# A change to a kernel

A Trainium2 kernel in raw Bass. Each change is traced through the code before it is run; then its result is given, and at the end why.

## The inputs

From the reference program:

~~~python
D_MODEL = 1024
BATCH = 1
SEQ = 512
DEPTH = 2
CHUNK = 64
Q_BLOCK = 128
N_A_LAYERS = DEPTH // 2
N_B_LAYERS = DEPTH - N_A_LAYERS
CONV_WIDTH = 31
D_FF = 4 * D_MODEL
N_HEADS = 8
QK_NOPE_DIM = 128
QK_ROPE_DIM = 64
QK_HEAD_DIM = QK_NOPE_DIM + QK_ROPE_DIM
V_HEAD_DIM = 128
Q_LORA_RANK = 384
KV_LORA_RANK = 256
ROPE_BASE = 10000.0
RMS_EPS = 1e-6
LN_EPS = 1e-5
DEPTH_2 = 1
DN_HEADS = 4
DN_HEAD_DIM = 128
DN_WIDTH = DN_HEADS * DN_HEAD_DIM
DN_QKV_WIDTH = 3 * DN_WIDTH
DN_CONV = 4
DN_CHUNK = 64
SWA_HEADS = 8
SWA_KV_HEADS = 2
SWA_HEAD_DIM = 64
SWA_GROUP = SWA_HEADS // SWA_KV_HEADS
SWA_WIDTH = SWA_HEADS * SWA_HEAD_DIM
SWA_KV_WIDTH = SWA_KV_HEADS * SWA_HEAD_DIM
WINDOW = 128
SWA_BLOCK = 128
REL_BUCKETS = 32
REL_MAX_DIST = 128
N_BRANCHES = 2
D_FF_2 = ((8 * D_MODEL // 3 + 255) // 256) * 256
D_IN = DN_QKV_WIDTH + DN_WIDTH + 2 * DN_HEADS + SWA_WIDTH + 2 * SWA_KV_WIDTH + N_BRANCHES * D_MODEL
EPS = 1e-6
_drawn_inputs = setup_inputs
def setup_inputs(seed=0):
    out = dict(first_inputs(seed))
    for name, value in second_inputs(seed + 1).items():
        if name != "x":
            out[name + "_2"] = value
    return out
def setup_inputs(seed=0):
    import zlib
    import numpy as np
    out = dict(_drawn_inputs(seed))
    spreads = {}
    factors = {'conv_b_pw1': 2.763,
     'conv_ln_b': 2.687,
     'mla_q_norm_g': 3.72,
     'attn_norm_2': 8.0,
     'dn_out_norm_2': 8.0,
     'swa_q_norm_2': 8.0,
     'swa_k_norm_2': 8.0,
     'swa_sinks_2': 200.0,
     'rel_bias_2': 23.291,
     'ffn_norm_2': 7.877}
    for name, (base, spread) in spreads.items():
        noise = np.random.default_rng([zlib.crc32(name.encode()), seed]).standard_normal(out[name].shape)
        drawn = base * np.exp(spread * noise) if base else spread * noise
        out[name] = __import__('jax').numpy.asarray(drawn.astype(out[name].dtype))
    for name, factor in factors.items():
        out[name] = (out[name] * factor).astype(out[name].dtype)
    return out
~~~

## The kernel

This version passes the check below. Parts that the changes do not touch are left out, as marked.

~~~python
import math
from contextlib import ExitStack
import concourse.bass as bass
from concourse import mybir
from concourse.alu_op_type import AluOpType as ALU
F32 = mybir.dt.float32
F32R = mybir.dt.float32r
ACT = mybir.ActivationFunctionType
AX_X = mybir.AxisListType.X
P = 128
SEQ = 512
TT = SEQ // P
# ... lines 13 to 24 left out
DN_H, DN_TAPS, DN_CH = 4, 4, 64
# ... lines 26 to 60 left out
START, WIDTH = {}, []
# ... lines 62 to 67 left out
    START[_name] = len(WIDTH)
# ... lines 69 to 73 left out
LAST = (START["ffn_0"] - 1, START["latent"] - 1, START["ffn_1"] - 1, START["sk"] - 1, START["ffn_2"] - 1)
BY_DVE = {c + i for c in LAST for i in range(3)} | {START["latent"] + 2, START["uq"], START["ffn_2"] + 2}
# ... lines 76 to 78 left out
for _i, (_name, _n, _r) in enumerate(STAGES):
# ... lines 80 to 100 left out
def build(nc, A, out):
    ctx = ExitStack()
    with ctx:
        def sb(name, shape, dt=F32):
            return ctx.enter_context(nc.sbuf_tensor(name, shape, dt))
        def sem(name):
            return ctx.enter_context(nc.semaphore(name))
# ... lines 108 to 111 left out
        xh = sb("xh", [P, DT, SEQ], F32R)
        xl = sb("xl", [P, DT, SEQ], F32R)
        hh = sb("hh", [P, DT, SEQ], F32R)
        hl = sb("hl", [P, DT, SEQ], F32R)
        Y = sb("Y", [P, DT, SEQ])
        Z = sb("Z", [P, 16, SEQ])
        E = sb("E", [P, 6, SEQ])
        SQ = sb("SQ", [P, 2, SEQ])
# ... lines 120 to 124 left out
        ps = ctx.enter_context(nc.psum_tensor("ps", [P, 8, SEQ], F32))
# ... lines 126 to 146 left out
        V = Z[:, 8:16, :].rearrange("p (t a) n -> p t (a n)", t=TT)
# ... lines 148 to 166 left out
        soft_sum, cum_exp = ps[:, STAT, 64:80], ps[:, STAT, 128:144]
        def by_head(t):
            return t.rearrange("p (h n) -> p h n", n=P)
# ... lines 170 to 176 stand in the diff
        def by_chunk(t):
            return t.rearrange("p (h e c) -> p h e c", h=DN_H, e=2)
        state_wq = tuple(t.rearrange("p a n -> p (a n)") for t in (NT[:, 0:2, :], Y[:, 0:2, :]))
# ... lines 180 to 188 left out
        def out_tile(t):
            return Z[:, 0:DN_H, tile_cols(t)]
        def k_rev(t):
            return Z[:, DN_H:2 * DN_H, tile_cols(t)]
# ... lines 193 to 197 left out
        sq_half = SQ[:, :, :].rearrange("p a (h n) -> p (a h) n", n=HALF)
# ... lines 199 to 203 left out
        WS, STATE, OUT_TURN = 4, 5, 4
# ... lines 205 to 209 left out
        raw_loaded = [sem("raw_loaded_even"), sem("raw_loaded_odd")]
        hi_ready, lo_ready, chunk_done = sem("hi_ready"), sem("lo_ready"), sem("chunk_done")
        pair_free = [sem("pair_free_even"), sem("pair_free_odd")]
        ones_loaded, vecs_loaded, onehot_loaded = sem("ones_loaded"), sem("vecs_loaded"), sem("onehot_loaded")
        consts_loaded, x_loaded = sem("consts_loaded"), [sem(f"x_loaded_{i}") for i in range(DT // 2)]
        eps_ready, pads_zeroed, y_zeroed = sem("eps_ready"), sem("pads_zeroed"), sem("y_zeroed")
        dve_step, act_step = sem("dve_step"), sem("act_step")
        post_sq, post_added, evac_half, half_done, post_summed, post_root, scaled, resid_half = map(
            sem, ("post_sq", "post_added", "evac_half", "half_done", "post_summed", "post_root", "scaled",
                  "resid_half"))
        pre_hi, pre_lo, q_hi, q_lo, pre_sq, pre_added, pre_summed, pre_root = map(
            sem, ("pre_hi", "pre_lo", "q_hi", "q_lo", "pre_sq", "pre_added", "pre_summed", "pre_root"))
        squares_ready, squares_summed = sem("squares_ready"), sem("squares_summed")
        root_ready, root_read = sem("root_ready"), sem("root_read")
        split_hi, split_done = sem("split_hi"), sem("split_done")
        first_hi, first_lo, squares_added = sem("first_hi"), sem("first_lo"), sem("squares_added")
        out_hi, out_lo = sem("out_hi"), sem("out_lo")
        gate_ready, taps_done, conv_ready = sem("gate_ready"), sem("taps_done"), sem("conv_ready")
        diag_ready, pe_taps_done, products_scaled, products_added = map(
            sem, ("diag_ready", "pe_taps_done", "products_scaled", "products_added"))
        shift_summed, shift_ready, tile_shifted, products_shifted, rest_summed, rest_squared, var_ready, centred = map(
            sem, ("shift_summed", "shift_ready", "tile_shifted", "products_shifted", "rest_summed", "rest_squared", "var_ready",
                  "centred"))
        mean_ready, rest_centred = sem("mean_ready"), sem("rest_centred")
        hidden_sq, hidden_hi, hidden_ready = map(sem, ("hidden_sq", "hidden_hi", "hidden_ready"))
        out_stored = sem("out_stored")
        tables_loaded, rows_loaded = sem("tables_loaded"), sem("rows_loaded")
        rel_summed, rel_copied, rel_stored, bias_loaded, rel_ones = map(
            sem, ("rel_summed", "rel_copied", "rel_stored", "bias_loaded", "rel_ones"))
        rotated, roped = sem("rotated"), sem("roped")
        scores_ready, max_ready, probs_ready, probs_scaled, probs_turned, probs_back, pv_done = map(
            sem, ("scores_ready", "max_ready", "probs_ready", "probs_scaled", "probs_turned", "probs_back",
                  "pv_done"))
        slot_done, slot_free, z_free, dn_sq, dn_summed, dn_root, dn_normed = map(
            sem, ("slot_done", "slot_free", "z_free", "dn_sq", "dn_summed", "dn_root", "dn_normed"))
        ba_ready, softplus_in, softplus_out, decay_ready, decay_summed, decay_exps, beta_exp_ready = map(
            sem, ("ba_ready", "softplus_in", "softplus_out", "decay_ready", "decay_summed", "decay_exps",
                  "beta_exp_ready"))
        dn_taps_done, dn_silu_ready = sem("dn_taps_done"), sem("dn_silu_ready")
        spread_ready, rows_summed, products_ready, tokens_turned = map(
            sem, ("spread_ready", "rows_summed", "products_ready", "tokens_turned"))
        row_exp_ready, diffs_ready, decays_ready, a_ready, qk_ready, qe_ready, tok_ready = map(
            sem, ("row_exp_ready", "diffs_ready", "decays_ready", "a_ready", "qk_ready", "qe_ready", "tok_ready"))
        a_turned, at_ready, w_ready, w_copied, u_ready, u_copied = map(
            sem, ("a_turned", "at_ready", "w_ready", "w_copied", "u_ready", "u_copied"))
        level_p, level_m, level_q, level_x, level_turned, level_t, level_last, level_done = map(
# ... lines 256 to 261 stand in the diff
            sem, ("gated_ready", "merged_ready", "side_gate", "side_clamped", "side_gated", "branch_stored",
                  "branch_loaded"))
        block = ctx.enter_context(nc.Block())
        def tap(k, j, h=0):
# ... lines 266 to 284 left out
        def pre_norms(i):
            first = (("ffn_pre", 0, xh, xl), ("kv_in", 0, xh, xl), ("ffn_pre", DT, xh, xl), ("attn_norm", 0, hh, hl),
                     ("ffn_norm", 0, xh, xl))[i]
            sets = [(first, pre_hi, pre_lo, 2 * DT * i)]
            if i == FFN0:
                sets.append((("mix_pre", DT, hh, hl), q_hi, q_lo, 0))
# ... lines 291 to 295 left out
        def gate_and_value(c):
            banks = ps[:, pair(c):pair(c) + 2, :]
            if c < START["ffn_2"] + 2:
                return banks[:, :, 0:HALF], banks[:, :, HALF:SEQ]
            return banks[:, 0:1, :], banks[:, 1:2, :]
        def in_form(c, t):
            return t.rearrange("p (a n) -> p a n", n=HALF if c < START["ffn_2"] + 2 else SEQ)
        def gated_blocks():
            c0, k0 = START["ffn_2"], 0
# ... lines 305 to 308 left out
        def _(sp):
            def load(c, h=0):
                p, w = c % 2, WIDTH[c]
                if c >= 2:
                    sp.wait_ge(lo_ready, h * 2 + (c - 1))
# ... lines 314 to 317 left out
                sp.dma_start(dst, src).then_inc(raw_loaded[p], 16)
            n = CONST_COLS["ones"][1]
            for j in range(0, DT, 2):
                sp.dma_start(resid[:, j:j + 2, :], A["x"][:, j:j + 2, :]).then_inc(x_loaded[j // 2], 16)
            sp.wait_ge(x_loaded[1], 16)
            sp.dma_start(K[:, 0:n], A["consts"][:, 0:n]).then_inc(ones_loaded, 16)
            sp.dma_start(PV[:, :], A["vecs"]).then_inc(vecs_loaded, 16)
            load(0)
            load(1)
            sp.dma_start(K[:, n:N_CONST], A["consts"][:, n:N_CONST]).then_inc(consts_loaded, 16)
            sp.dma_start(small[0:BUCKETS, COLS["rel"][0]:COLS["rel"][1]], A["rel_bias"]).then_inc(rows_loaded, 16)
            for n in ("a_log", "dt_bias", "sinks"):
                sp.dma_start(cols(n), A[n].partition_broadcast(P)).then_inc(rows_loaded, 16)
            sp.dma_start(Z[:, 13:16, :], A["tables"]).then_inc(tables_loaded, 16)
            for c, n in runs(2, N_CHUNK, (START["pw2"] + 2, START["ffn_1"] + 4)
                              + tuple(range(START["ffn_0"] + 4, START["ffn_0"] + 5 + SW_H)) + tuple(range(START["side"] + 4, START["side"] + 13))):
                if START["side"] + 4 <= c < START["side"] + 12:
                    j = c - START["side"] - 4
                    emptied(sp, START["side"] + j)
                    sp.dma_start(branch_scratch.ap()[j], RS[:, :]).then_inc(branch_stored, 16)
# ... lines 338 to 344 stand in the diff
                if c == START["pw2"] + 2:
                    sp.wait_ge(conv_ready, DT)
                    sp.dma_start(onehot, A["onehot"]).then_inc(onehot_loaded, 16)
                if START["ffn_0"] + 4 <= c < START["ffn_0"] + 4 + SW_H:
                    sp.wait_ge(rel_copied, 1)
                    i = c - START["ffn_0"] - 4
                    sp.dma_start(rel_scratch.ap()[i:i + 1], rel_rows[i:i + 1, :].unsqueeze(1).to_broadcast(
                        [1, P, RELW])).then_inc(rel_stored, 16)
                if c == START["ffn_1"] + 4:
                    sp.wait_ge(rel_stored, 16 * SW_H)
                    sp.wait_ge(resid_half, DT * (MIX1 + 1))
                    for h in range(SW_H):
                        src = bass.AP(rel_scratch, h * P * RELW + P - 1, [[RELW - 1, P], [1, 2 * P]])
                        sp.dma_start(bias[:, h, :], src).then_inc(bias_loaded, 16)
                if n > 3:
                    with sp.Fori(0, n // 2) as h:
# ... lines 361 to 367 left out
            for m in range(4):
                emptied(sp, N_CHUNK - 4 + m)
                sp.dma_start(out[:, 2 * m:2 * m + 2, :], resid[:, 2 * m:2 * m + 2, :]).then_inc(out_stored, 16)
            sp.wait_ge(out_stored, 64)
        @block.gpsimd
        def _(pool):
# ... lines 374 to 380 left out
            def add_products(j, h=0):
                for i in range(1, POOL_TAPS):
# ... lines 383 to 385 left out
                    pool.tensor_tensor(pool_sum[j % 2], product[0] if i == 1 else pool_sum[j % 2], product[i],
                                       ALU.add).then_inc(products_added, 1)
# ... lines 388 to 413 left out
            def out_rest():
                c = START["w_out"]
                p = c % 2
                pool.wait_ge(out_hi, 1)
                pool.wait_ge(chunk_done, c - 1)
                pool.tensor_tensor(wlo[:, p, 0:CW // 2], wraw[:, p, 0:CW // 2], whi[:, p, 0:CW // 2],
                                   ALU.subtract).then_inc(out_lo, 1)
# ... lines 421 to 428 stand in the diff
                    out_rest()
                    continue
                if n > 3:
                    with pool.Fori(0, n // 2) as h:
                        rest(c, h)
                        rest(c + 1, h)
                    if n % 2:
                        rest(c + n - 1)
# ... lines 437 to 442 stand in the diff
            def step(ins):
                steps[0] += 1
                ins.then_inc(act_step, 1)
# ... lines 446 to 455 left out
            def square(stage, src, j=0):
# ... lines 457 to 459 left out
                act.activation(SQ[:, at % 2, :], src, ACT.Square).then_inc(squares_ready, 1)
# ... lines 461 to 478 left out
            def boundary(i):
# ... lines 480 to 502 left out
                for m in range(2):
# ... lines 504 to 508 left out
                    for n in range(2):
                        act.activation(SQ[:, n, :], Y[:, 2 * m + n, :], ACT.Square).then_inc(post_sq, 1)
# ... lines 511 to 709 left out
            def attend(n_keys, scale, group, dst):
                def back(it):
# ... lines 712 to 715 left out
                    act.activation(SQ[:, it % 2, 0:nk], ps[:, TURN[it % 2], 0:nk], ACT.Copy).then_inc(probs_back, 1)
# ... lines 717 to 781 left out
            def unit_back(u):
# ... lines 783 to 785 left out
                act.activation(unit_halves(SQ[:, u % 2, :], u), unit_halves(ps[:, UNIT_TURN, :], u),
# ... lines 787 to 837 left out
                if 2 <= s < 10:
                    dn_square_of(s - 2)
            z_copy(SLOTS - 1)
# ... lines 841 to 850 stand in the diff
                step(ins)
                sums = cols("ba")[:, DN_H * t:DN_H * (t + 1)]
                step(act.activation(sums, sums, ACT.Ln, scale=1.0 / P, bias=eps_rms))
                step(act.activation(sums, sums, ACT.Exp, scale=-0.5))
                for h in range(DN_H):
                    ins = act.activation(out_tile(t)[:, h, :], out_tile(t)[:, h, :], ACT.Copy,
# ... lines 857 to 863 left out
            def level_copy(t, lv):
                for g in range(2):
                    act.wait_ge(level_turned, 8 * t + 2 * lv + g - 1)
                    act.activation(inverse[g][:, HALF:SEQ], ps[:, LEVEL_Q[g], HALF:SEQ], ACT.Copy).then_inc(level_t, 1)
            for t in range(TT):
# ... lines 869 to 872 left out
                act.activation(row_exp, ps[:, ROWS, :], ACT.Exp).then_inc(row_exp_ready, 1)
                head(START["side"] + 2 * t + 1)
                act.wait_ge(diffs_ready, t + 1)
                act.activation(a_mat, a_mat, ACT.Exp, scale=-1.0)
                act.activation(qk[par], qk[par], ACT.Exp).then_inc(decays_ready, 1)
                act.wait_ge(tokens_turned, t + 1)
                for h in range(DN_H):
                    k, hp = DN_H * t + h, slice(h * P, (h + 1) * P)
                    act.activation(kbe[:, hp], ps[:, K_TOK, hp], ACT.Copy, scale=col("beta_exp", k))
                    act.activation(k_rev(t)[:, h, :], ps[:, K_TOK, hp], ACT.Copy, scale=col("rev_exp", k))
# ... lines 883 to 893 left out
                head(START["side"] + 2 * t + 2)
# ... lines 895 to 902 left out
                act.activation(vb_u(t), by_head(ps[:, U_BANK, :]), ACT.Copy).then_inc(u_copied, 1)
            head(START["side"] + 2 * TT + 1)
            copy_out(2 * TT - 2)
            copy_out(2 * TT - 1)
            norm_out(TT - 1)
# ... lines 908 to 914 left out
            def out_weights():
                c = START["w_out"]
# ... lines 917 to 927 left out
            for m in range(4):
# ... lines 929 to 935 left out
                act.activation(xh[:, 2 * m:2 * m + 2, :], ps[:, pair(c):pair(c) + 2, :], ACT.Copy).then_inc(merged_hi, 1)
# ... lines 937 to 988 left out
        def _(dve):
# ... lines 990 to 1022 left out
            def boundary(i, full, evacuate):
# ... lines 1024 to 1034 left out
                def add(m, half):
                    dve.wait_ge(scaled, 2 * DT * i + DT * half + 2 * m + 2)
                    r = resid[:, 2 * m:2 * m + 2, TOK[half]]
                    dve.tensor_tensor(r, r, Y[:, 2 * m:2 * m + 2, TOK[half]], ALU.add).then_inc(resid_half, 1)
# ... lines 1039 to 1124 left out
            dve.tensor_tensor(Y[:, 0, :], Y[:, 0, :], Y[:, 1, :], ALU.add).then_inc(squares_added, 1)
# ... lines 1126 to 1137 left out
            def gate(j, h=0):
# ... lines 1139 to 1144 left out
                dve.scalar_tensor_tensor(out=dst, in0=ps[:, 2 * at:2 * at + 1, :], scalar=bias_,
                                         in1=SQ[:, at:at + 1, :], op0=ALU.add, op1=ALU.mult).then_inc(pair_free[at], 1)
            def tap_add(j, h, chain, m, done, taps=DVE_TAPS, shifted_sum=False):
# ... lines 1148 to 1166 left out
                dve.scalar_tensor_tensor(out=NT[:, at:at + 1, :] if last else acc, in0=x, scalar=tap(k, j, h), in1=was,
                                         op0=ALU.mult, op1=ALU.add).then_inc(taps_done, 1)
# ... lines 1169 to 1213 left out
            def centre(j):
                dve.scalar_tensor_tensor(out=Y[:, j, :], in0=ps[:, REST_MEAN, :], scalar=-1.0 / D, in1=Y[:, j, :],
                                         op0=ALU.mult, op1=ALU.add).then_inc(centred, 1)
# ... lines 1217 to 1405 left out
            def unit_begin(u):
# ... lines 1407 to 1409 left out
                step(dve.scalar_tensor_tensor(out=scores, in0=scores, scalar=SW_D ** -0.5,
                                              in1=bias[:, 2 * j:2 * j + 2, 2 * P - unit_keys(u):2 * P],
                                              op0=ALU.mult, op1=ALU.add))
# ... lines 1413 to 1417 left out
            def unit_finish(u):
                dve.wait_ge(probs_ready, UNIT0 + u + 1)
                for h in range(2):
                    ins = dve.tensor_scalar(unit_col("row_sum", u, h), unit_col("row_sum", u, h),
                                            unit_col("sink_exp", u, h), None, ALU.add)
# ... lines 1423 to 1429 left out
            def unit_low(j):
                dve.wait_ge(split_hi, SPLIT0["swa"] + j + 1)
                dve.tensor_tensor(hl[:, 4 + j, :], ps[:, UNIT_OUT, :], hh[:, 4 + j, :],
                                  ALU.subtract).then_inc(split_done, 1)
            def dn_tap(s, back):
# ... lines 1435 to 1437 left out
                if back:
                    dve.wait_ge(dn_taps_done, 3 * s + back)
                    ins = dve.scalar_tensor_tensor(out=dst, in0=src, scalar=w, in1=dst, op0=ALU.mult, op1=ALU.add)
# ... lines 1441 to 1459 left out
            dve.tensor_tensor(by_bank("dt_in"), sv_ba[:, :, :, P + DN_H:P + 2 * DN_H],
                              cols("dt_bias").unsqueeze(1).unsqueeze(1).to_broadcast([P, 2, 2, DN_H]),
                              ALU.add).then_inc(softplus_in, 1)
# ... lines 1463 to 1467 left out
            for s in range(1, SLOTS):
# ... lines 1469 to 1476 left out
                if s == 1:
                    dve.wait_ge(softplus_out, 1)
                    step(dve.scalar_tensor_tensor(out=soft_sum, in0=cols("dt_in"), scalar=0.0, in1=soft_sum,
                                                  op0=ALU.max, op1=ALU.add))
# ... lines 1481 to 1492 left out
            def spread_decay(t):
                k0 = COLS["decay"][0] + DN_H * t
                dve.tensor_copy(by_head(spread), small[:, k0:k0 + DN_H].unsqueeze(2)
# ... lines 1496 to 1499 left out
            dve.wait_ge(dn_normed, 2 * DN_H)
            ident_h = bcast_heads(ident)
            def new_values(n):
# ... lines 1503 to 1508 stand in the diff
            def new_state(n):
                dve.wait_ge(sum_ready, n + 1)
                for h in range(DN_H):
                    hp = slice(h * P, (h + 1) * P)
                    ins = dve.scalar_tensor_tensor(out=state[:, hp], in0=state[:, hp],
# ... lines 1514 to 1519 stand in the diff
                                         op1=ALU.mult).then_inc(qe_ready, 1)
            def chunks_turned(t):
                return t.rearrange("p (e c) -> p e c", e=2)[:, ::-1, :]
# ... lines 1523 to 1529 left out
            def branch_term(j):
                c = START["side"] + j
# ... lines 1532 to 1534 left out
            for t in range(TT):
# ... lines 1536 to 1540 left out
                dve.wait_ge(row_exp_ready, t + 1)
                for h in range(DN_H):
                    hp = slice(h * P, (h + 1) * P)
                    dve.scalar_tensor_tensor(out=a_mat[:, hp], in0=ps[:, ROWS, hp], scalar=col("cum", DN_H * t + h),
                                             in1=const("decay_mask"), op0=ALU.subtract, op1=ALU.add)
                    ins = dve.scalar_tensor_tensor(out=qk[par][:, hp].rearrange("p (e c) -> p e c", e=2),
                                                   in0=chunks_turned(ps[:, ROWS, hp]), scalar=col("cum", DN_H * t + h),
                                                   in1=chunks_turned(const("decay_mask_t")), op0=ALU.subtract, op1=ALU.add)
# ... lines 1549 to 1558 left out
                dve.scalar_tensor_tensor(out=qk[par], in0=ps[:, KQ, :], scalar=float(P) ** -0.5, in1=qk[par],
                                         op0=ALU.mult, op1=ALU.mult).then_inc(qk_ready, 1)
# ... lines 1561 to 1563 left out
                step(dve.tensor_tensor(by_head(level_mask), by_head(a_mat), bcast_heads(const("inv_mask")[:, 0:P]),
# ... lines 1565 to 1569 left out
                step(dve.tensor_tensor(by_head(turn_mask), by_head(ps[:, A_TURN, :]), bcast_heads(const("first_mask_t")),
                                       ALU.mult))
                dve.tensor_tensor(Y[:, 6:8, HALF:SEQ].rearrange("p g (h n) -> p g h n", n=P),
                                  ident.unsqueeze(1).unsqueeze(1).to_broadcast([P, 2, 2, P]),
                                  turn_mask.rearrange("p (g h n) -> p g h n", g=2, n=P), ALU.subtract).then_inc(level_x, 2)
# ... lines 1575 to 1577 left out
                for lv in range(1, 6):
                    mask = const("inv_mask")[:, lv * P:(lv + 1) * P].unsqueeze(1).to_broadcast([P, 2, P])
                    for g in range(2):
                        hs = slice(g * HALF, (g + 1) * HALF)
                        dve.wait_ge(level_p, 10 * t + 2 * lv + g - 1)
                        dve.tensor_tensor(halves(level_mask[:, hs]), halves(ps[:, LEVEL_P[g], 0:HALF]), mask,
                                          ALU.mult).then_inc(level_m, 1)
                    if lv == 5:
                        clamp_gate(2 * t + 1)
                    for g in range(2):
                        if lv < 5:
                            part, done = slice(0, HALF), level_x
                            dve.wait_ge(level_q, 8 * t + 2 * lv + g - 1)
# ... lines 1591 to 1594 left out
                                          ALU.subtract).then_inc(done, 1)
                    if t == 0 and lv < 3:
                        dve.memset(v_new[lv - 1][other_rows(lv - 1), :], 0.0)
                    if t == 0 and lv == 5:
# ... lines 1599 to 1604 stand in the diff
                        decayed_queries(t)
                dve.wait_ge(level_done, 2 * (t + 1))
            branch_term(2 * TT - 1)
# ... lines 1608 to 1613 stand in the diff
                                  ALU.subtract).then_inc(split_done, 1)
            dve.wait_ge(z_ready, 1)
            for i in range(DN_H):
# ... lines 1617 to 1623 left out
            for m in range(4):
# ... lines 1625 to 1630 left out
                dve.tensor_tensor(term, term, branch_pair[m], ALU.add).then_inc(merged_ready, 1)
                dve.wait_ge(merged_hi, m + 1)
                dve.tensor_tensor(xl[:, 2 * m:2 * m + 2, :], term, xh[:, 2 * m:2 * m + 2, :],
                                  ALU.subtract).then_inc(pair_free[p], 1)
            def add_output(c, m):
                multiplied(dve, c)
                r = resid[:, 2 * m:2 * m + 2, :]
                dve.tensor_tensor(r, r, ps[:, pair(c):pair(c) + 2, :], ALU.add).then_inc(pair_free[c % 2], 1)
            def out_boundary():
                last = LAST[OUT]
                (name, at, hi, lo), hi_sem, lo_sem, base = pre_norms(OUT)[0]
                def add_half(m, half):
# ... lines 1643 to 1648 left out
                    dve.tensor_tensor(r, r, half_bank(c, half), ALU.add).then_inc(
# ... lines 1650 to 1668 left out
                for half in range(2):
                    dve.wait_ge(pre_sq, DT * OUT + 4 + 2 * half)
                    for n in (4, 2, 1):
                        ins = dve.tensor_tensor(Z[:, 0:n, TOK[half]], Z[:, 0:n, TOK[half]], Z[:, n:2 * n, TOK[half]],
                                                ALU.add)
# ... lines 1674 to 1678 left out
            for c0, n, k0 in gated_blocks():
                for j in range(n):
# ... lines 1681 to 1686 left out
                    if c == START["ffn_2"]:
# ... lines 1688 to 1691 left out
                    dve.tensor_tensor(in_form(c, hl[:, j, :]), value, in_form(c, hh[:, j, :]),
# ... lines 1693 to 1696 left out
        def _(pe):
            def stats(stage, weights=ones, tiles=None):
# ... lines 1699 to 1702 left out
                for j in tiles:
                    pe.wait_ge(squares_ready, base + j + 1)
                    pe.matmul(ps[:, STAT_BANKS[stage][0], :], weights, SQ[:, (base + j) % 2, :], start=j == 0,
# ... lines 1706 to 1712 left out
            def project(c, hi, lo, h=0, k_tiles=DT, k0=0, need=None, second=None, second_need=None,
                        paired=True, midway=None, hooks={}, start=True, bank=None):
                if start:
                    start_chunk(c, h)
                p = c % 2
                bank = 2 * p if bank is None else bank
                order = ([(n, k) for k in range(k_tiles) for n in range(2)] if need and paired else
                         [(n, k) for n in range(2) for k in range(k_tiles)])
                for n, k in order:
                    if midway and (n, k) == (1, 0):
                        midway()
                    if (n, k) in hooks:
                        hooks[(n, k)]()
                    if n and second:
                        hi, lo = second
                    if need and n == 0:
                        need(k)
                    if second_need and n == 1:
                        second_need(k)
                    w = slice(k * 2 * P + n * P, k * 2 * P + (n + 1) * P)
                    for q, (wt, xt) in enumerate(passes(hi, lo, whi, wlo)):
                        ins = pe.matmul(ps[:, bank + n, :], wt[:, p, w], xt[:, k0 + k, :],
                                        start=k == 0 and q == 0, stop=k == k_tiles - 1 and q == 2)
                ins.then_inc(chunk_done, 1)
# ... lines 1737 to 1846 left out
            def rest_square(j):
                at = SQUARES0["ln"] + j
                pe.wait_ge(squares_ready, at + 1)
                pe.matmul(ps[:, SUMS, :], ones, SQ[:, at % 2, :], start=j == 0, stop=j == DT - 1).then_inc(squares_summed, 1)
# ... lines 1851 to 1870 left out
            def ffn(layer):
                c0 = START[f"ffn_{layer}"]
                def block_of(b, first=0, n=8):
                    for j in range(first, 4):
                        project(c0 + j, xh, xl, b * 4)
                    for j in range(4, n):
                        project(c0 + j, hh, hl, b * 4, need=(lambda k: pe.wait_ge(
# ... lines 1878 to 1907 left out
            for m in range(6):
                project(START["uq"] + m, xh, xl, k_tiles=3, k0=2, need=operand("q") if m == 0 else None,
                        hooks=turns.get(m, {}))
# ... lines 1911 to 2015 left out
            def slot(s, hooks):
# ... lines 2017 to 2031 left out
                for m in range(3 * DT):
                    for at, work in hooks:
# ... lines 2034 to 2036 left out
                    wt, xt = passes(xh, xl, whi, wlo)[m % 3]
# ... lines 2038 to 2041 left out
            project(START["sq"] + 1, hh, hl, hooks={(1, 0): lambda: stats("swa_k0", half_ones),
                                                    (1, 4): lambda: stats("swa_q0", half_ones)})
            project_tokens(START["sv_ba"], DT, P + 8, need=operand("attn2"),
                           hooks={2: lambda: stats("swa_k1", half_ones), 3: lambda: stats("swa_q1", half_ones)})
# ... lines 2046 to 2051 left out
            for s in range(SLOTS):
                def of(work, u):
                    return lambda: work(u)
                hooks = []
                if s == 0:
                    hooks += [(2, lambda: stats("swa_q2", half_ones)), (11, lambda: stats("swa_q3", half_ones)),
                              (12, first_scores), (20, of(unit_scores, 1))]
                if s == 1:
                    hooks += [(6, first_turn), (11, of(unit_values, 0))]
                if s == 2:
                    hooks.append((2, decay_sums))
                if 4 <= s < 12:
                    hooks.append((2, of(dn_stat, s - 4)))
                if s:
                    hooks.append((14 if s == 1 else 11, of(unit_turn, s)))
                    if s + 1 < SLOTS:
                        hooks.append((16 if s == 1 else 14, of(unit_scores, s + 1)))
                    hooks.append((21 if s == 1 else 20, of(unit_values, s)))
                if s == SLOTS - 1:
                    hooks.append((22, of(rows, 0)))
                slot(s, hooks)
# ... lines 2073 to 2076 left out
            def side(n):
                for i in range(side_at[0], side_at[0] + n):
                    j, r = i // 36, i % 36
                    c, p = START["side"] + j, (START["side"] + j) % 2
                    if r < 24:
# ... lines 2082 to 2086 left out
                        hi, lo = xh, xl
                    else:
# ... lines 2089 to 2093 left out
                        hi, lo = hh, hl
# ... lines 2095 to 2102 left out
            def with_state(n):
                e, par = n % 2, n // 2 % 2
                if e == 0:
                    pe.wait_ge(w_copied, n // 2 + 1)
                    pe.wait_ge(qe_ready, n // 2 + 1)
# ... lines 2108 to 2132 stand in the diff
                tok = slice(t * P, (t + 1) * P)
                if t:
                    rows(t)
                    with_state(2 * t - 2)
# ... lines 2137 to 2149 left out
                    pe.wait_ge(u_copied, t)
                for h, hp in heads:
                    ins = pe.transpose(ps[:, V_TOK, hp], Z[:, 2 * DN_H + h, tok], ident)
# ... lines 2153 to 2159 stand in the diff
                    pe.wait_ge(state_ready, 2 * t - 1)
                for h, hp in heads:
                    ins = pe.transpose(ps[:, A_TURN, hp], a_mat[:, hp], ident)
                ins.then_inc(a_turned, 1)
                if t:
# ... lines 2165 to 2171 stand in the diff
                        pe.wait_ge(at_ready, t + 1)
                        pe.wait_ge(tok_ready, t + 1)
                    side(4 if lv in (1, 5) else 5)
                    for g in range(2):
                        pe.wait_ge(level_x, 10 * t + 2 * lv + g - 1)
# ... lines 2177 to 2182 left out
                    for g in range(2):
                        if lv > 1:
                            for i in range(2):
# ... lines 2186 to 2191 stand in the diff
                        if lv > 1:
                            pe.wait_ge(level_t, 8 * t + 2 * lv + g - 3)
                        for i in range(2):
                            hp = slice((2 * g + i) * P, (2 * g + i + 1) * P)
                            ip, up = slice(i * P, (i + 1) * P), slice(HALF + i * P, HALF + (i + 1) * P)
                            if lv < 5:
# ... lines 2198 to 2202 left out
                        ins.then_inc(level_q if lv < 5 else level_last, 1)
                side(6)
# ... lines 2205 to 2214 left out
            def turn_out(h):
                if h == 0:
                    pe.wait_ge(out_scaled, TT)
                    pe.wait_ge(state_ready, 2 * TT)
                for t in range(TT):
                    ins = pe.matmul(ps[:, OUT_TURN + h, tile_cols(t)], out_tile(t)[:, h, :], swap, start=True, stop=True)
# ... lines 2221 to 2228 stand in the diff
            project(c + 3, xh, xl)
            for m in range(4):
                project(START["dn"] + m, hh, hl, k_tiles=4, k0=4, need=operand("dn") if m == 0 else None)
            c = START["w_out"]
# ... lines 2233 to 2239 left out
            project(c, xh, xl, need=out_need, start=False)
            project(c + 1, xh, xl)
            project_half(c + 2, 0, xh, xl)
            project_half(c + 3, 0, xh, xl)
            project_half(c + 2, 1, xh, xl)
            project_half(c + 3, 1, xh, xl)
# ... lines 2246 to 2249 left out
            for half in range(2):
                project_half(c + 4, half, xh, xl, need=lambda k: pe.wait_ge(lo_sem, base + DT * half + k + 1),
                             midway=((0, 6), pre_sums) if half else None)
                project_half(c + 5, half, xh, xl)
            for c0, n, k0 in gated_blocks():
                for j in range(0 if k0 else 2, n):
                    project(c0 + j, xh, xl)
                for m in range(4):
                    project(c0 + n + m, hh, hl, k_tiles=n, need=(lambda k: emptied(pe, c0 + k)) if m == 0 else None)
def pack(inputs):
# ... lines 2260 to 2265 left out
    def beside(*parts):
        return np.concatenate(parts, axis=1)
# ... lines 2268 to 2271 left out
    for name, w, n in (("pw2", a["conv_w_pw2"][0], 4), ("wo", a["mla_w_o"][0], 4), ("w_out", a["w_out_2"][0], 4),
# ... lines 2273 to 2287 left out
    c, w = START["uq"], a["mla_w_uq"][0].reshape(Q_LORA, NH, QKD)
# ... lines 2289 to 2301 left out
    for j in range(DT):
        g = 2824 + D + j * P
        b = a["w_branch_swa_2"][0][:, j * P:(j + 1) * P]
        c = START["side"] + j
# ... lines 2306 to 2310 left out
    c, t0 = START["ffn_2"], 0
# ... lines 2312 to 2381 left out
~~~

## The check

Each version is built for the chip and then run in the instruction-level simulator with its race detector on. The run must end, and the outputs must be finite and agree with the reference within bounds. A version can fail by a data race, a semaphore race, a deadlock, NaN or inf, wrong values, a read of memory that it has not written, or a refusal by the build. The simulator fills memory that was never written with NaN and refuses most reads of bytes that still belong to an earlier tile.

## Change 1, to the kernel above

~~~diff
--- before.py
+++ after.py
@@ -170,7 +170,7 @@
         spread, row_exp, a_mat, a_turn = E[:, 0, :], E[:, 1, :], E[:, 2, :], Y[:, 5, :]
         level_mask = E[:, 0, :]
         qk, kbe = (E[:, 3, :], E[:, 4, :]), E[:, 5, :]
-        state, turn_mask, junk = Y[:, 4, :], SQ[:, 0, :], SQ[:, 1, :]
+        state, turn_mask, both_new, junk = Y[:, 4, :], SQ[:, 0, :], SQ[:, 1, :], hl[:, 0, :]
         v_new = (Y[:, 2, :], Y[:, 3, :])
         def by_quarter(t):
             return t.rearrange("p a n -> p (a n)").rearrange("p (h q c) -> p h q c", h=DN_H, q=4)
@@ -256,6 +256,7 @@
             sem, ("level_p", "level_m", "level_q", "level_x", "level_turned", "level_t", "level_last", "level_done"))
         ws_ready, new_ready, sum_ready, o_ready, o_copied, state_ready, out_scaled, out_turned = map(
             sem, ("ws_ready", "new_ready", "sum_ready", "o_ready", "o_copied", "state_ready", "out_scaled", "out_turned"))
+        new_joined, out_added = sem("new_joined"), sem("out_added")
         merged_hi, gate_scaled, hidden_raw = map(sem, ("merged_hi", "gate_scaled", "hidden_raw"))
         z_ready = sem("z_ready")
         gated_ready, merged_ready, side_gate, side_clamped, side_gated, branch_stored, branch_loaded = map(
@@ -338,7 +339,7 @@
                 if c == START["side"] + 12:
                     sp.wait_ge(branch_stored, 16 * DT)
                     sp.wait_ge(u_copied, TT)
-                    sp.wait_ge(o_copied, 2 * TT)
+                    sp.wait_ge(o_ready, TT)
                     for m in range(DT // 2):
                         sp.dma_start(branch_pair[m], branch_scratch.ap()[2 * m:2 * m + 2].rearrange(
                             "t p n -> p t n")).then_inc(branch_loaded, 16)
@@ -421,8 +422,13 @@
                 pool.wait_ge(hi_ready, c + 1)
                 pool.tensor_tensor(wlo[:, p, CW // 2:CW], wraw[:, p, CW // 2:CW], whi[:, p, CW // 2:CW],
                                    ALU.subtract).then_inc(lo_ready, 1)
+            def join_values(t):
+                pool.wait_ge(new_ready, 2 * t + 2)
+                if t:
+                    pool.wait_ge(o_ready, t)
+                pool.tensor_tensor(both_new, v_new[0], v_new[1], ALU.add).then_inc(new_joined, 1)
             for c, n in runs(DT + 2, N_CHUNK, [c + i for c in LAST for i in (0, 3)] +
-                             [START["uq"] + 1, START["w_out"], START["w_out"] + 1, START["ffn_2"] + 3]):
+                             [START["side"] + i for i in range(2 * TT + 1)] + [START["uq"] + 1, START["w_out"], START["w_out"] + 1, START["ffn_2"] + 3]):
                 if c in BY_DVE:
                     continue
                 if c == START["w_out"]:
@@ -437,6 +443,8 @@
                 else:
                     for k in range(n):
                         rest(c + k)
+                if START["side"] + 2 < c < START["side"] + 2 * TT and (c - START["side"]) % 2:
+                    join_values((c - START["side"]) // 2 - 1)
         @block.scalar
         def _(act):
             steps = [0]
@@ -841,10 +849,10 @@
             unit_output(3)
             def copy_out(n):
                 r = other_rows(n)
-                act.wait_ge(o_ready, n + 1)
+                act.wait_ge(new_ready, n + 1)
                 act.activation(out_tile(n // 2)[r], by_head(ps[r, WS, :]), ACT.Copy).then_inc(o_copied, 1)
             def norm_out(t):
-                act.wait_ge(o_copied, 2 * t + 2)
+                act.wait_ge(out_added, t + 1)
                 for h in range(DN_H):
                     ins = act.activation(junk[:, h * P:(h + 1) * P], out_tile(t)[:, h, :], ACT.Square,
                                          accum_out=col("ba", DN_H * t + h))
@@ -1503,6 +1511,8 @@
                 r = own_rows(n)
                 if n % 2 == 0:
                     dve.wait_ge(u_copied, n // 2 + 1)
+                    if n:
+                        dve.wait_ge(new_joined, n // 2)
                 dve.wait_ge(ws_ready, n + 1)
                 dve.tensor_tensor(by_head(v_new[n % 2][r, :]), vb_u(n // 2)[r], by_head(ps[r, WS, :]),
                                   ALU.subtract).then_inc(new_ready, 1)
@@ -1514,6 +1524,10 @@
                                                    scalar=col("state_decay", n // 2 % 2 * 8 + 2 * h + n % 2),
                                                    in1=ps[:, STATE, hp], op0=ALU.mult, op1=ALU.add)
                 ins.then_inc(state_ready, 1)
+            def add_out(t):
+                dve.wait_ge(o_copied, 2 * t + 2)
+                dve.wait_ge(o_ready, t + 1)
+                dve.tensor_tensor(out_tile(t), out_tile(t), by_head(ps[:, WS, :]), ALU.add).then_inc(out_added, 1)
             def decayed_queries(t):
                 dve.scalar_tensor_tensor(out=state_q[t % 2], in0=out_tile(t),
                                          scalar=float(P) ** -0.5, in1=by_head(row_exp), op0=ALU.mult,
@@ -1599,6 +1613,8 @@
                         dve.memset(state, 0.0)
                     if lv == 1:
                         clamp_gate(2 * t)
+                    if lv == 2 and t:
+                        add_out(t - 1)
                     if lv == 3:
                         branch_term(2 * t)
                     if lv == 4:
@@ -1608,6 +1624,7 @@
             for n in (2 * TT - 2, 2 * TT - 1):
                 new_values(n)
                 new_state(n)
+            add_out(TT - 1)
             def gated_rest(i):
                 dve.wait_ge(split_hi, SPLIT0["dn"] + i + 1)
                 dve.tensor_tensor(hl[:, 4 + i, :], ps[:, OUT_TURN + i, :], hh[:, 4 + i, :],
@@ -2108,25 +2125,28 @@
                 if n:
                     pe.wait_ge(state_ready, n)
                     pe.wait_ge(o_copied, n)
+                if e == 0 and n:
+                    pe.wait_ge(out_added, n // 2)
                 for h, hp in heads:
                     both = state_wq[par][:, (2 * h + e) * P:(2 * h + e + 1) * P]
                     ins = pe.matmul(ps[:, WS, hp], both, state[:, hp], start=h == 0, stop=h == DN_H - 1)
                 ins.then_inc(ws_ready, 1)
-            def chunk_out(n):
-                t = n // 2
-                if n % 2 == 0:
-                    pe.wait_ge(qk_ready, t + 1)
-                    if n:
-                        pe.wait_ge(row_exp_ready, min(t + 2, TT))
-                else:
+            def state_sums(n):
+                if n % 2 == 0 and n:
+                    pe.wait_ge(row_exp_ready, min(n // 2 + 2, TT))
+                elif n % 2:
                     pe.wait_ge(at_ready, min((n + 3) // 2, TT))
                 pe.wait_ge(new_ready, n + 1)
                 for h, hp in heads:
-                    ins = pe.matmul(ps[:, STATE, hp], k_rev(t)[:, h, :], v_new[n % 2][:, hp], start=True, stop=True)
+                    ins = pe.matmul(ps[:, STATE, hp], k_rev(n // 2)[:, h, :], v_new[n % 2][:, hp], start=True, stop=True)
                 ins.then_inc(sum_ready, 1)
+            def tile_out(t, parts):
+                pe.wait_ge(qk_ready, t + 1)
+                pe.wait_ge(o_copied, 2 * t + 2)
                 for h, hp in heads:
-                    ins = pe.matmul(ps[:, WS, hp], qk[t % 2][:, hp], v_new[n % 2][:, hp], start=False,
-                                    stop=h == DN_H - 1, skip_group_check=True)
+                    for i, values in enumerate(parts):
+                        ins = pe.matmul(ps[:, WS, hp], qk[t % 2][:, hp], values[:, hp], start=i == 0,
+                                        stop=i == len(parts) - 1)
                 ins.then_inc(o_ready, 1)
             for t in range(TT):
                 par = t % 2
@@ -2153,7 +2173,7 @@
                 ins.then_inc(tokens_turned, 1)
                 side(6)
                 if t:
-                    chunk_out(2 * t - 2)
+                    state_sums(2 * t - 2)
                 side(6)
                 pe.wait_ge(a_ready, t + 1)
                 if t:
@@ -2165,7 +2185,7 @@
                     with_state(2 * t - 1)
                 side(8)
                 if t:
-                    chunk_out(2 * t - 1)
+                    state_sums(2 * t - 1)
                 pe.wait_ge(qk_ready, t + 1)
                 for lv in range(1, 6):
                     if lv == 1:
@@ -2186,6 +2206,9 @@
                                 ip, up = slice(i * P, (i + 1) * P), slice(HALF + i * P, HALF + (i + 1) * P)
                                 ins = pe.transpose(ps[:, LEVEL_Q[g], up], inverse[g][:, ip], ident)
                             ins.then_inc(level_turned, 1)
+                    if lv == 2 and t:
+                        pe.wait_ge(new_joined, t)
+                        tile_out(t - 1, (both_new,))
                     side(4 if lv in (1, 5) else 5)
                     for g in range(2):
                         pe.wait_ge(level_m, 10 * t + 2 * lv + g - 1)
@@ -2221,8 +2244,8 @@
                 ins.then_inc(out_turned, 1)
             with_state(2 * TT - 2)
             c = START["gate0"]
-            project(c, xh, xl, hooks={(0, 4): lambda: chunk_out(2 * TT - 2), (1, 0): lambda: with_state(2 * TT - 1),
-                                      (1, 4): lambda: chunk_out(2 * TT - 1)})
+            project(c, xh, xl, hooks={(0, 4): lambda: state_sums(2 * TT - 2), (1, 0): lambda: with_state(2 * TT - 1),
+                                      (1, 4): lambda: state_sums(2 * TT - 1), (1, 6): lambda: tile_out(TT - 1, v_new)})
             project(c + 1, xh, xl, hooks={(0, 7): lambda: turn_out(0), (1, 1): lambda: turn_out(1),
                                           (1, 3): lambda: turn_out(2), (1, 5): lambda: turn_out(3)})
             project(c + 2, xh, xl)
~~~

### Trace

1. Hunks in order.
 - `both_new` takes `SQ[:, 1, :]`, and `junk` moves to `hl[:, 0, :]`, which is F32R.
 - Semaphores `new_joined` and `out_added` appear.
 - SP, before loading `side + 12`, waits `o_ready` TT in place of `o_copied` 2·TT.
 - Pool gains `join_values(t)`, its side chunks become runs of one, and the join runs after `rest(c)`.
 - ACT `copy_out(n)` waits `new_ready`, and `norm_out(t)` waits `out_added`.
 - DVE `new_values` waits `new_joined` for even n > 0. `add_out` is added at lv 2 and after the loop.
 - PE `with_state` waits `out_added`. `chunk_out` splits into `state_sums` and `tile_out`. The calls move, including the gate0 hooks.

2. Pool calls. The condition `START["side"] + 2 < c < START["side"] + 2 * TT` with an odd offset gives offsets 3, 5, 7, so t = 0, 1, 2. The breaks `START["side"] + i` for i = 0..8 make each side chunk its own run, so no join is skipped inside a Fori. `new_joined` ends at 3. PE waits 1, 2, 3 for t = 1, 2, 3. DVE waits `n // 2` = 1, 2, 3 for n = 2, 4, 6. The counts agree.

3. Can Pool block the weights that PE needs in order to feed it? `join_values(0)` follows `rest(side+3)`, which needs ACT `head(side + 2*1 + 1)`, early in ACT's iteration 1. It then waits `new_ready` 2. `new_values(1)` needs `ws_ready` 2, from `with_state(1)` in PE's iteration 1. Pool has then supplied up to side+3, and iteration 1 consumes about chunks side+2 and side+3. The next rest, side+4, is for iteration 2. `join_values(1)` needs `new_ready` 4 and `o_ready` 1, the latter from lv 2 of iteration 1. No Pool cycle appears.

4. Buffer `both_new`. Pool overwrites it only after `o_ready` t, that is after `tile_out(t - 1)` has read it, and PE reads it after `new_joined` t. Earlier readers of SQ half 1 are the SWA unit matmuls. They precede `with_state(0)` on PE, and MATMULs complete in program order, so `ws_ready`, then `new_ready` 2, orders Pool behind them. Both operands and the result are SBUF fp32, legal for Pool.

5. Buffer `v_new`. The zero halves come from `dve.memset(v_new[lv - 1][other_rows(lv - 1), :], 0.0)` at t = 0, ahead of `new_ready` 1. `new_values(2)` overwrites `v_new[0]` after `new_joined` 1 and `ws_ready` 3. The latter lies behind `state_sums(0)` on PE. `new_values(3)` on `v_new[1]` inherits the join wait and has `ws_ready` 4. This closes.

6. Bank WS = 4, n = 2t-2 and 2t-1. `with_state(n)` writes. DVE reads own rows and raises `new_ready` n+1. ACT now copies the other rows after `new_ready` n+1, so the two readers do not overlap. `with_state(n+1)` waits `state_ready` n+1 and `o_copied` n+1. `tile_out(t-1)` waits `o_copied` 2t, and `add_out(t-1)` reads after `o_ready` t. The next even `with_state(2t)` waits `out_added` t. First trip n = 0 waits nothing. n = 2 (iteration 2) waits 1, from iteration 1. n = 6, after the loop, waits 3, from iteration 3. No collision.

7. Could a level bank be bank 4? Lv 1 begins with waits on `qk_ready`, `at_ready` and `tok_ready`; some matmul lines are left out. A W or U product in WS after the levels would come behind `level_done`, which DVE signals after its `add_out`.

8. Accumulation flags. In `tile_out` with one part, `start=i == 0` and stop are both true per head. Each start clears the bank's bits, but every head's columns are already final. With `v_new` as two parts, the second matmul directly follows its own start. By the Trainium skill's PSUM page a start clears bits and not data, so earlier heads keep their values. In `with_state` only h == 0 starts, and later heads overwrite clear columns.

9. Arithmetic. Formerly q·S plus qk·v_new[n%2] was taken on other rows. Now q·S is copied and qk·(v0+v1) is added on all rows. This needs qk to be zero between chunks. `const("decay_mask_t")` supplies that; its contents are left out. Its name and the per-chunk `cum` suggest a mask local to one chunk. The other direction is causally masked. Nothing printed contradicts this.

10. Buffer qk. `tile_out(t-1)` reads `qk[(t-1)%2]` at iteration t, lv 2. Its next writer is DVE in iteration t+1 after `row_exp_ready` t+2, behind `rows(t+1)` on PE. This closes. `out_tile(t)` holds q until `decayed_queries(t)`, and `copy_out(2t)` comes behind `qe_ready` through `with_state`.

11. Bank STATE. The even branch drops `qk_ready`, but PE waited `qk_ready` n//2+1 before the levels of the previous iteration. The `row_exp_ready` and `at_ready` waits keep their values: n = 1 gives 2, n = 7 gives min(5, 4) = 4.

12. SP wait. `tile_out(TT-1)` waits `o_copied` 8, so `o_ready` 4 implies the old condition and adds the last reads of `qk` and `v_new`. It is met inside gate0, which is `side + 8`, before the chunk at `side + 12`. No cycle.

13. `junk` in `hl[:, 0, :]`. Among the visible uses of `hl` are `unit_low` and `gated_rest`, which write tiles 4+, `side`, which reads tiles 4+ of `hh, hl`, `project(... hh, hl, k_tiles=4, k0=4)`, and ffn_2's writes much later. The sq readers of hl come before `with_state(0)` on PE. Where `vb_u` and `branch_pair` live is left out, so an overlap there cannot be excluded. Only the fp32 accumulator output matters, and an F32R throwaway output is harmless.

14. ACT order. `norm_out(t-1)` waits `out_added` t. DVE reaches `add_out` after its lv 2 `level_q` waits, which need ACT's `level_copy(t, 1)`. PE's `tile_out` needs `copy_out(2t-1)` before `level_copy(t, 2)`. PE raises lv 2's `level_turned` before `tile_out`, so `level_copy(t, 1)` itself does not block. A `norm_out` placed ahead of `level_copy(t, 1)` would hang. A placement behind it, with the copies early, is free. The deciding lines 883 to 902 are left out.

15. Tail. PE: `state_sums(6)`, `with_state(7)` (waits `o_copied` 7, `state_ready` 7), `state_sums(7)`, `tile_out(3)` (waits `o_copied` 8). ACT: `head(side+9)`, `copy_out(6)`, `copy_out(7)`, `norm_out(3)` on `out_added` 4. DVE: `new_state(7)`, then `add_out(3)`. The chain runs forward. `turn_out(0)` overwrites bank 4 after `out_scaled` TT, behind `add_out(3)`.

16. Weighing. No fault is established by a printed line. The riskiest new access is the write of WS by `tile_out` amid the levels, closed by `pe.wait_ge(o_copied, 2 * t + 2)` before it and `pe.wait_ge(out_added, n // 2)` after it. What remains open is a hang through the hidden place of `norm_out`, ahead of an overlap on `hl[:, 0, :]` and the mask's contents. A pass is forecast with that reserve.

Verdict before the run: it passes the check (chance of passing: 68 in 100).

### Result

The version passed the check. It also gave the right result on a Trainium2 chip.

## Why change 1 passed

A near version failed with a data race:

~~~text
RaceCondition: Single-core race (core 0)
WRITE(E) without proper synchronization with prior op READ(E) which is PE instruction #6874, but this WRITE is only synchronized with PE instructions through #6850. The current op is SDMA packets on HWDGE queue of SP (qSPDynamicHW) engines 0,1,2,3,4,5,6,7,8,9,10,11,12,13,14,15 (#160 on engine 0).
Prior Instruction I-13732 :  PE Matmult out=[dt.float32@ps_set+2048:[[4096, 128], [1, 128]]] in=[dt.float32@Y_set+1536:[[4096, 128], [1, 128]], dt.float32@E_set+2048:[[3072, 128], [1, 128]]] start_tensor_calc=False stop_tensor_calc=True tile_size=(128, 128) tile_position=(0, 0) 
[cut]
~~~

From that version to this one:

~~~diff
--- before.py
+++ after.py
@@ -340,5 +340,5 @@
                     sp.wait_ge(branch_stored, 16 * DT)
                     sp.wait_ge(u_copied, TT)
-                    sp.wait_ge(o_copied, 2 * TT)
+                    sp.wait_ge(o_ready, TT)
                     for m in range(DT // 2):
                         sp.dma_start(branch_pair[m], branch_scratch.ap()[2 * m:2 * m + 2].rearrange(
~~~

The weak place is SP's reload before `side + 12`, which writes `branch_pair`. In the original, `copy_out(n)` waited `o_ready`, so `o_copied` 8 implied that all qk·v_new matmuls were finished. The change makes `copy_out` wait `new_ready`, and `tile_out` itself waits `o_copied` 2t+2. `o_copied` 8 is therefore reached before `tile_out(3, v_new)` runs.

The near version kept `sp.wait_ge(o_copied, 2 * TT)`, and the checker named the pair. The prior op is a PE matmul into ps+2048, bank 4 (`WS`), reading Y+1536 (`Y[:, 3, :]`, `v_new[1]`) and E+2048 (`E[:, 4, :]`, `qk[1]`). Its start is False and its stop True: part i = 1, head 0, of `tile_out(3, v_new)`. The other op is the SP queue's DMA write to E, ordered with PE only through #6850, while the read is #6874.

This version waits `o_ready` TT = 4. The fourth increment sits on the last matmul of `tile_out(3)`, and the skill page states that MATMULs complete in program order, so every qk read is done. `tile_out(3)` had waited `o_copied` 8, so the old condition is included. The deciding rule, that a wait covers only what its increment follows, is read from the code and confirmed by the message.

The trace in hindsight. The forecast was right. Step 12 decided it: `o_ready` 4 contains the old `o_copied` 8 and adds the last reads of `qk` and `v_new`. Step 13 left the place of `branch_pair` open; the message shows that the SP DMA writes E, where `qk` lies. Step 16 ranked the `WS` write as riskiest, while the near run broke at the SP wait. Step 14 rested on left-out lines about `norm_out`, step 9 on the unseen contents of `decay_mask_t`, and step 7 partly on hidden matmuls. The pass settles that no hang arises and that values agree; the separate chip run gave the right result too.

To carry over. When a change makes a semaphore fire before the last matmul that it used to follow, recheck every other waiter on it, above all a DMA queue that reuses those buffers, and name the last reader that its new wait covers.
